# A change to a kernel

A Trainium2 kernel in Tile. Each change is traced through the code before it is run; then its result is given, and at the end why.

## The inputs

From the reference program:

~~~python
D_MODEL = 1024
BATCH = 1
SEQ = 2048
DEPTH = 1
GRID_W = 64
CTX_LEN = 256
N_MOD = 6
H_ATTN = 8
KV_ATTN = 2
HD_ATTN = 64
GQA_GROUP = H_ATTN // KV_ATTN
ATTN_WIDTH = H_ATTN * HD_ATTN
KV_WIDTH = KV_ATTN * HD_ATTN
ROPE_THETA = 10000.0
ROPE_PAIRS_AXIS = HD_ATTN // 4
Q_BLOCK = 128
H_GDN = 4
DK_GDN = 128
DV_GDN = 128
GDN_QK = H_GDN * DK_GDN
GDN_QKV_WIDTH = H_GDN * (2 * DK_GDN + DV_GDN)
GDN_WIDTH = H_GDN * DV_GDN
GDN_CHUNK = 64
SHORT_CONV = 3
MIX_WIDTH = ATTN_WIDTH + GDN_WIDTH
IN_SPLITS = (ATTN_WIDTH, KV_WIDTH, KV_WIDTH, GDN_QKV_WIDTH, GDN_WIDTH, H_GDN, H_GDN, H_GDN, H_GDN)
IN_WIDTH = ATTN_WIDTH + 2 * KV_WIDTH + GDN_QKV_WIDTH + GDN_WIDTH + 4 * H_GDN
D_FF = 2816
FFN_CONV = 3
EPS = 1e-6
kernel_name = "hymba_style_attn_gdn_dit_block"
_drawn_inputs = setup_inputs
def setup_inputs(seed: int = 0) -> dict:
    key = jax.random.key(seed)
    ks = jax.random.split(key, 24)
    f32 = jnp.float32
    L = DEPTH
    def normal(k, shape, scale):
        return scale * jax.random.normal(k, shape, f32)
    def gain(k, shape):
        return 1.0 + 0.05 * jax.random.normal(k, shape, f32)
    a_log = jnp.log(jax.random.uniform(ks[12], (2, L, H_GDN), f32, 1.0, 16.0))
    dt = jnp.exp(jax.random.uniform(ks[13], (2, L, H_GDN), f32, float(np.log(1e-3)), float(np.log(1e-1))))
    dt_bias = dt + jnp.log(-jnp.expm1(-dt))
    return {
        "x": normal(ks[0], (BATCH, SEQ, D_MODEL), 1.0),
        "c": normal(ks[1], (BATCH, D_MODEL), 1.0),
        "ctx": normal(ks[2], (BATCH, CTX_LEN, D_MODEL), 1.0),
        "c_ctx": normal(ks[3], (D_MODEL,), 1.0),
        "w_mod": normal(ks[4], (L, D_MODEL, N_MOD * D_MODEL), 0.5 * D_MODEL ** -0.5),
        "b_mod": normal(ks[5], (L, N_MOD * D_MODEL), 0.02),
        "norm1_g": gain(ks[6], (L, D_MODEL)),
        "w_in": normal(ks[7], (L, D_MODEL, IN_WIDTH), D_MODEL ** -0.5),
        "q_norm_g": gain(ks[8], (L, HD_ATTN)),
        "k_norm_g": gain(ks[9], (L, HD_ATTN)),
        "attn_out_g": gain(ks[10], (L, ATTN_WIDTH)),
        "conv_qkv_w": normal(ks[11], (L, SHORT_CONV, GDN_QKV_WIDTH), SHORT_CONV ** -0.5),
        "a_log_f": a_log[0],
        "a_log_b": a_log[1],
        "dt_bias_f": dt_bias[0],
        "dt_bias_b": dt_bias[1],
        "gdn_norm_g": gain(ks[14], (L, DV_GDN)),
        "w_out": normal(ks[15], (L, MIX_WIDTH, D_MODEL), MIX_WIDTH ** -0.5),
        "norm2_g": gain(ks[16], (L, D_MODEL)),
        "w_up": normal(ks[17], (L, D_MODEL, 2 * D_FF), D_MODEL ** -0.5),
        "ffn_conv_w": normal(ks[18], (L, FFN_CONV, 2 * D_FF), FFN_CONV ** -0.5),
        "ffn_conv_b": normal(ks[19], (L, 2 * D_FF), 0.02),
        "w_down": normal(ks[20], (L, D_FF, D_MODEL), D_FF ** -0.5),
        "final_norm_g": gain(ks[21], (D_MODEL,)),
    }
def setup_inputs(seed=0):
    import zlib
    import numpy as np
    out = dict(_drawn_inputs(seed))
    spreads = {}
    factors = {'ctx': 5.204,
     'norm1_g': 4.635,
     'q_norm_g': 8.0,
     'k_norm_g': 8.0,
     'attn_out_g': 25.66,
     'a_log_f': 3.335,
     'gdn_norm_g': 7.881,
     'norm2_g': 3.79,
     'ffn_conv_b': 8.0}
    for name, (base, spread) in spreads.items():
        noise = np.random.default_rng([zlib.crc32(name.encode()), seed]).standard_normal(out[name].shape)
        drawn = base * np.exp(spread * noise) if base else spread * noise
        out[name] = jnp.asarray(drawn.astype(out[name].dtype))
    for name, factor in factors.items():
        out[name] = (out[name] * factor).astype(out[name].dtype)
    return out
~~~

## The kernel

This version passes the check below. Parts that the changes do not touch are left out, as marked.

~~~python
import re
from contextlib import ExitStack, contextmanager
import numpy as np
import concourse.bass as bass
import concourse.tile as tile
from concourse import mybir
from concourse._compat import with_exitstack
F32 = mybir.dt.float32
F32R = mybir.dt.float32r
F16 = mybir.dt.float16
BF16 = mybir.dt.bfloat16
AF = mybir.ActivationFunctionType
ALU = mybir.AluOpType
AX = mybir.AxisListType.X
PSUM = bass.MemoryType.PSUM
DRAM = bass.MemoryType.DRAM
P = 128
D = 1024
KT = D // P
T = 2048
TC = 256
NCH = T // 512
NTT = T // P
NCC = TC // P
NCK = NCC + NTT
HD = 64
HA = 8
KV = 2
HG = 4
NG = 12
DFF = 2816
NJ = DFF // P
# ... lines 33 to 38 left out
RINGS = dict(s=3, o=1, g=4, p=4, hp=2, lp=2, ht=2, lt=1, q=2, h=4, fa=1, at=1, fb=2, tT=1, tk=1, st=2, t=2, fin=1)
# ... lines 40 to 43 left out
XB, LATER, KVW, DTB, PEC = 13, 3, 10.0, 5, 4.0
ADDG, LOG = (2, 3, 7), (0, 1, 2, 4)
HI, LO = 5, 17
C_C, C_CC, C_BM, C_N1, C_N2, C_FN, C_CQ, C_FC, C_FB = 0, 8, 16, 64, 72, 80, 88, 124, 256
C_END = 300
# ... lines 49 to 54 left out
def host_constants():
# ... lines 56 to 58 left out
    parts = [
# ... lines 60 to 106 left out
class Lazy:
# ... lines 108 to 113 left out
    def __getitem__(self, idx):
        idx = idx if isinstance(idx, tuple) else (idx,)
        shape, box = [], []
        for d, n in enumerate(self.shape):
            i = idx[d] if d < len(idx) else slice(None)
            a, b, _ = i.indices(n) if isinstance(i, slice) else (i, i + 1, 1)
# ... lines 120 to 129 left out
    def bitcast(self, dtype):
        return self._next(self.shape, lambda x: x.bitcast(dtype), dtype=dtype)
# ... lines 132 to 138 left out
        self.free, self.made, self.given = [0.0] * bufs, {}, {}
# ... lines 140 to 157 left out
class Plan:
# ... lines 159 to 168 left out
    def tile(self, pool, shape, dtype, tag, name, bufs):
        ring = self.rings.setdefault((id(pool), tag), Ring(bufs))
        root = Root(name, lambda: pool.tile(shape, dtype, tag=tag, name=name, bufs=bufs), ring, psum=any(pool is x for x in self.psum))
        return Lazy(root, shape, dtype)
# ... lines 173 to 256 left out
    def order(self, weights):
# ... lines 258 to 274 left out
        for o in ops:
            how, w, *ahead = weights[o.track]
            rest = level[o.idx] / top[o.track] if how == "path" else 1.0 - o.done / self.spent[o.track]
# ... lines 278 to 297 left out
        for _ in range(n):
# ... lines 299 to 353 left out
class Direct:
    def __init__(self, nc):
        self.PE, self.V, self.S, self.G, self.SY = nc.tensor, nc.vector, nc.scalar, nc.gpsimd, nc.sync
    def tile(self, pool, shape, dtype, tag, name, bufs):
        return pool.tile(shape, dtype, tag=tag, name=name, bufs=bufs)
    @contextmanager
    def group(self):
        yield
# ... lines 362 to 368 left out
):
    nc = tc.nc
    V, S, G, PE, SY = nc.vector, nc.scalar, nc.gpsimd, nc.tensor, nc.sync
    const = ctx.enter_context(tc.tile_pool(name="const", bufs=1))
    dram = ctx.enter_context(tc.tile_pool(name="dram", bufs=1, space=DRAM))
# ... lines 374 to 381 left out
    x1c = dram.tile([P, KT, T + 2], F32, name="x1c")
    h2c = dram.tile([NCH, P, KT, 512], F32, name="h2c")
    hcd = dram.tile([P, 2, KT, TC], F32, name="hcd")
    rsc = dram.tile([2, NCK, HG, 12, 3, P], BF16, name="rsc")
    cols = const.tile([P, C_END], F32, name="cols")
    SY.dma_start(out=cols, in_=cols_d)
    k32 = const.tile([P, K_TLF], F32, name="k32")
    SY.dma_start(out=k32, in_=k32_d[:, 0:K_TLF])
# ... lines 390 to 393 left out
    mod2 = const.tile([P, 32], F32, name="mod2")
    aff2 = const.tile([P, 8], F32, name="aff2")
    p12 = ExitStack()
    c1 = p12.enter_context(tc.tile_pool(name="c1", bufs=1, side="right"))
# ... lines 398 to 401 left out
    def rsqrt_pool(out, in_, n, scale, G=G):
        sh = list(out.shape)
        G.tensor_scalar(out=out, in0=in_, scalar1=scale, scalar2=EPS, op0=ALU.mult, op1=ALU.add)
        G.tensor_tensor(out=out, in0=out, in1=mhalf.broadcast_to(sh), op=ALU.pow)
    def rep_rstd(e, ps_pool, ps_tag, ps_bufs, rs_pool, rs_bufs, ps, w, tag):
        n, m = (w + P - 1) // P, min(P, w)
        rc = e.tile(rs_pool, [P, 2 * n], F32, "nrc", f"nrc_{tag}", rs_bufs)
        e.V.tensor_scalar(out=rc[:m], in0=ps[:m, :2 * n], scalar1=1.0 / D, scalar2=EPS, op0=ALU.mult, op1=ALU.add)
        e.G.tensor_tensor(out=rc[:m], in0=rc[:m], in1=mhalf[:m].broadcast_to([m, 2 * n]), op=ALU.pow)
        rs = e.tile(ps_pool, [P, 512], F32, ps_tag, f"nrs_{tag}", ps_bufs)
        dg = e.tile(rs_pool, [P, n, m], F32, "ndg", f"ndg_{tag}", rs_bufs)
        for i in range(n):
            t = min(m, w - i * P)
            e.V.tensor_scalar(out=dg[:m, i, :t], in0=ident[:m, m - t:m], scalar1=rc[:m, 2 * i:2 * i + 1], scalar2=None,
                              op0=ALU.mult)
        e.PE.matmul(out=rs[:, :w], lhsT=ones[:m, :], rhs=dg[:m].rearrange("p a b -> p (a b)")[:, :w], start=True,
                    stop=True)
        return rs[:, :w]
    def square_sum(pool, acc, x, k, tag):
        if k == 0:
            S.activation(out=acc, in_=x, func=AF.Square)
        else:
            sq = pool.tile([P, acc.shape[1]], F32, tag="nsq", name=f"nsq_{tag}_{k}", bufs=2)
            S.activation(out=sq, in_=x, func=AF.Square)
            V.tensor_tensor(out=acc, in0=acc, in1=sq, op=ALU.add)
    def norm_sums(ps_pool, ps_tag, acc, w, tag):
        ps = ps_pool.tile([P, 512], F32, tag=ps_tag, name=f"nps_{tag}")
        for i, a in enumerate(range(0, w, P)):
            b = min(a + P, w)
            a = min(a, max(b - P, 0))
            PE.matmul(out=ps[:b - a, 2 * i:2 * i + 2], lhsT=acc[:, a:b], rhs=ones[:, 0:2], start=True, stop=True)
        return ps
    def norm_stats(sq_pool, ps_pool, rs_pool, x, w, tag):
        acc = sq_pool.tile([P, w], F32, tag="nacc", name=f"nacc_{tag}")
        for k in range(KT):
            square_sum(sq_pool, acc, x[:, k, :], k, tag)
        ps = norm_sums(ps_pool, "nps", acc, w, tag)
        return rep_rstd(Direct(nc), ps_pool, "nps", 1, rs_pool, 2, ps, w, tag)
    def prods(ps, hi_l, lo_l, hi_r, lo_r, n, first=True, last=True):
# ... lines 441 to 446 left out
    def split_ring(pool, src, kt, nm, bufs=3):
        raw = pool.tile([P, 8, P], F32, tag="raw", name=f"raw_{nm}", bufs=2)
        SY.dma_start(out=raw[:, :kt], in_=src)
        ws = pool.tile([P, 2, 8, P], F32R, tag="ws", name=f"ws_{nm}", bufs=bufs)
        S.copy(out=ws[:, 0, :kt], in_=raw[:, :kt])
        G.tensor_tensor(out=ws[:, 1, :kt], in0=raw[:, :kt], in1=ws[:, 0, :kt].bitcast(F32), op=ALU.subtract)
        return ws
# ... lines 454 to 456 left out
    pst = p1.enter_context(tc.tile_pool(name="pst", bufs=2, space=PSUM, reuse_waits="tile"))
    psn = p1.enter_context(tc.tile_pool(name="psn", bufs=1, space=PSUM, reuse_waits="tile"))
    pq = ExitStack()
    xp = pq.enter_context(tc.tile_pool(name="xp", bufs=XB, side="right", reuse_waits="tile"))
    np_ = pq.enter_context(tc.tile_pool(name="np", bufs=1, side="right", reuse_waits="tile"))
    def load_w(e, src, nm_):
        ws = []
        for k in range(KT):
            if k % 2 == 0:
                raw = e.tile(xp, [P, 2, 256], F32, "x", f"raw_{nm_}{k}", XB)
# ... lines 467 to 473 left out
        ps = e.tile(ps1, [P, 512], F32, "pp", f"pq_{nm_}", 3)
# ... lines 475 to 486 left out
        e.SY.dma_start(out=t12, in_=rope_d[:, 4 * c:4 * c + 4])
        gv = rows[:, ro:ro + 64]
        e.G.tensor_tensor(out=t12[:, :, 0, :], in0=t12[:, :, 0, :],
                        in1=gv.unsqueeze(1).broadcast_to([P, 4, 64]), op=ALU.mult)
# ... lines 491 to 501 left out
        e.S.activation(out=sq, in_=pv, func=AF.Square)
        ss = e.tile(wk, [P, 4], F32, "ss", f"hss_{nm_}", 3)[:, :nh]
        e.V.tensor_reduce(out=ss, in_=sq, axis=AX, op=ALU.add)
        rsqrt_pool(ss, ss, nh, 1.0 / HD, G=e.G)
        y = e.tile(wk, [P, 4, HD], F32, "hn", f"hn_{nm_}", 2)[:, :nh, :]
        e.V.tensor_tensor(out=y, in0=pv, in1=ss.unsqueeze(2).broadcast_to([P, nh, HD]), op=ALU.mult)
# ... lines 508 to 516 left out
        e.V.tensor_tensor(out=a, in0=y, in1=t12[:, i, 0, :].unsqueeze(1).broadcast_to([P, nh, HD]), op=ALU.mult)
        e.V.tensor_tensor(out=a, in0=a, in1=b, op=ALU.add)
        return a
    def put(e, wk, a, nh, nm_, dst):
        st = e.tile(wk, [P, 4, 2, HD], F32R, "st", f"st_{nm_}", 3)[:, :nh]
        e.S.copy(out=st[:, :, 0, :], in_=a)
        e.V.tensor_tensor(out=st[:, :, 1, :], in0=a, in1=st[:, :, 0, :].bitcast(F32), op=ALU.subtract)
        def fin():
            pt = e.tile(pst, [P, 512], F32, "pt", f"pt_{nm_}", 2)
# ... lines 526 to 534 left out
    def front(plan, wk):
        V, S, G, PE, SY = plan.V, plan.S, plan.G, plan.PE, plan.SY
# ... lines 537 to 564 left out
        def stats(i, x):
            w = TC if i < 0 else 512
            ps = mk(psn, [P, 512], F32, "nps", f"nps_a{i}", 1)
            acc = mk(np_, [P, w], F32, "nacc", f"nacc_a{i}", 1)
# ... lines 569 to 589 left out
        S.activation(out=sil, in_=cols[:, 0:16].rearrange("p (b k) -> p k b", b=2), func=AF.Silu)
        mps = mk(pst, [P, 512], F32, "pt", "mps", 2)
        for nb in range(4):
# ... lines 593 to 595 left out
            for kp in range(KT // 2):
# ... lines 597 to 599 left out
                last = len(plan.ops) - 1
# ... lines 601 to 607 left out
            for j in range(4):
                cb = 4 * nb + j
                PE.transpose(out=mps[:, 2 * cb:2 * cb + 2], in_=row[:, j * P:(j + 1) * P], identity=ident[:2, :2])
        rs = stats(0, x)
        V.tensor_tensor(out=mod1, in0=mps[:, 0:32].rearrange("p (a b) -> p a b", b=2),
                        in1=cols[:, C_BM:C_BM + 16].unsqueeze(2).broadcast_to([P, 16, 2]), op=ALU.add)
        V.tensor_scalar(out=aff1, in0=mod1[:, 8:16, :], scalar1=1.0, scalar2=None, op0=ALU.add)
        V.tensor_tensor(out=aff1, in0=aff1, in1=cols[:, C_N1:C_N1 + 8].unsqueeze(2).broadcast_to([P, 8, 2]),
                        op=ALU.mult)
        plan.gate = last
        plan.track = "w"
        SY.dma_start(out=rows, in_=rows_d.partition_broadcast(P))
        wkv = []
        for k in range(KT):
            raw = mk(xp, [P, 272], F32, "x", f"raw_kv{k}", XB)
# ... lines 623 to 649 left out
        for i in range(NCH):
# ... lines 651 to 655 left out
            if i + 1 < NCH:
                x, rs = xn, stats(i + 1, xn)
# ... lines 658 to 660 left out
        rs = stats(-1, x)
# ... lines 662 to 678 left out
    with tc.tile_pool(name="wk", bufs=2, reuse_waits="tile") as wk:
        hl, ab, rows, sil, ws = front(Plan(tc, ps1, pst, psn), wk)
# ... lines 681 to 695 left out
    def decay_setup():
# ... lines 697 to 699 left out
        with tc.tile_pool(name="dp", bufs=1, side="right", reuse_waits="tile") as dp:
# ... lines 701 to 752 left out
                r = dp.tile([P, NCK, 8], F32, tag="rest", name=f"rest_{nm}")
# ... lines 754 to 763 left out
        with tc.tile_pool(name="dr", bufs=1, side="right", reuse_waits="tile") as dp:
            b16 = dp.tile([P, P], BF16, name="b16")
            V.tensor_copy(out=b16, in_=ident)
            for d in range(2):
                rt = dp.tile([n4, 12, 3, P], BF16, tag="rt", name=f"rt{d}")
                G.memset(rt, 1.0)
                for nm, sets in (("off", ((0, 0, 1.0), (1, 1, -1.0), (2, 0, 1.0))),
                                 ("loc", ((1, 1, -1.0), (2, 0, 1.0))), ("gbl", ((0, 0, 1.0),))):
                    for j in range(3):
                        pt = pst.tile([P, 1024], BF16, tag="pb", name=f"rtp{d}{nm}{j}")
# ... lines 774 to 783 left out
    rp = rpx.enter_context(tc.tile_pool(name="rp", bufs=1, reuse_waits="tile"))
    def load_g(blk):
        ws = rp.tile([P, 2, KT, P], F32R, tag="ws", name=f"ws_g{blk}", bufs=2)
        for kh in range(2):
            raw = rp.tile([P, 4, P], F32, tag="raw", name=f"raw_g{blk}_{kh}", bufs=3)
# ... lines 789 to 793 left out
    with tc.tile_pool(name="zp", bufs=2, reuse_waits="tile") as zp_:
# ... lines 795 to 811 left out
    with ExitStack() as pg:
# ... lines 813 to 815 left out
        tp = pg.enter_context(tc.tile_pool(name="tp", bufs=2, reuse_waits="tile"))
        def tokens_front(blk, y, ck0, nt, nm):
# ... lines 818 to 820 left out
            pt = pst.tile([P, 512], F32, tag="pt", name=f"pt_{nm}")
# ... lines 822 to 860 left out
        mps2 = psn.tile([P, 512], F32, tag="nps", name="mps2")
        def mod_piece(cb):
            parts = []
            for kh in range(2):
                w = rp.tile([P, 4, P], F32, tag="raw", name=f"wm2_{cb}_{kh}", bufs=3)
                SY.dma_start(out=w, in_=wm2[cb, :, 4 * kh:4 * kh + 4, :])
                G.tensor_tensor(out=w, in0=w, in1=sil[:, 4 * kh:4 * kh + 4, 0:1].broadcast_to([P, 4, P]), op=ALU.mult)
                acc = tp.tile([P, P], F32, tag="wacc", name=f"wacc_{cb}_{kh}", bufs=2)
# ... lines 869 to 871 left out
            PE.matmul(out=mps2[:, 2 * cb:2 * cb + 2], lhsT=parts[0], rhs=ones[:, 0:2], start=True, stop=True)
        def conv(blk, c, u, w):
            y = up.tile([P, 512], F32, tag="y", name=f"y{blk}_{c}", bufs=YB)[:, :w]
            for j in range(3):
                cw = cols[:, C_CQ + 3 * blk + j:C_CQ + 3 * blk + j + 1]
# ... lines 877 to 880 left out
            S.activation(out=y, in_=y, func=AF.Silu)
            return blk, y, 0 if c < 0 else NCC + 4 * c, w // P, f"{blk}_{c}"
        fronts, backs = [], []
        mods = list(range(32))
        def drain(n):
            while len(backs) > (n if blk < 8 else 0):
                backs.pop(0)()
            while len(fronts) > n:
                b = tokens_front(*fronts.pop(0))
                if b:
                    backs.append(b)
        for blk in range(NG):
# ... lines 893 to 896 left out
            for c in ([-1] if blk >= 4 else []) + list(range(NCH)):
                h_, w = ((hc[:, 0], hc[:, 1]), TC) if c < 0 else (hl[c], 512)
                ps = ps1.tile([P, 512], F32, tag="pp", name=f"pg_{blk}_{c}")
                prods(ps[:, :w], lambda k: ws[:, 0, k, :], lambda k: ws[:, 1, k, :],
                      lambda k: h_[0][:, k, :], lambda k: h_[1][:, k, :], KT)
                u = up.tile([P, 514], F32, tag="u", name=f"u_{blk}_{c}", bufs=UB)
                S.copy(out=u[:, 1:1 + w], in_=ps[:, :w])
                if c <= 0:
                    G.memset(u[:, 0:1], 0.0)
                else:
                    S.copy(out=u[:, 0:1], in_=before[:, 512:513])
                    S.copy(out=before[:, 513:514], in_=u[:, 1:2])
                    fronts.append(conv(blk, c - 1, before, 512))
                if c in (-1, NCH - 1):
                    G.memset(u[:, 1 + w:2 + w], 0.0)
                    fronts.append(conv(blk, c, u, w))
                before = u
                drain(1 if (blk, c) < (NG - 1, 2) else 0)
                if mods and not 4 <= blk < 8:
                    mod_piece(mods.pop(0))
        drain(0)
        drain(0)
        V.tensor_tensor(out=mod2, in0=mps2[:, 0:64].rearrange("p (a b) -> p a b", b=2)[:, :, 0],
                        in1=cols[:, C_BM + 16:C_BM + 48], op=ALU.add)
        V.tensor_scalar(out=aff2, in0=mod2[:, 16:24], scalar1=1.0, scalar2=None, op0=ALU.add)
        V.tensor_tensor(out=aff2, in0=aff2, in1=cols[:, C_N2:C_N2 + 8], op=ALU.mult)
    rpx.close()
    p1.close()
    pc = ExitStack()
    c2 = pc.enter_context(tc.tile_pool(name="c2", bufs=1, side="right", reuse_waits="tile"))
# ... lines 927 to 930 left out
    G.dma_start(out=kb, in_=kb_d[:, 0:B_ER])
    G.dma_start(out=er, in_=kb_d[0:12, B_ER:B_END])
    G.dma_start(out=lv16, in_=k32_d[:, K_LV:K_END])
    for h in range(HG):
        V.tensor_copy(out=i16[:, h * P:(h + 1) * P], in_=ident)
# ... lines 936 to 947 left out
    def attention(plan):
        V, S, G, PE, SY = plan.V, plan.S, plan.G, plan.PE, plan.SY
# ... lines 950 to 964 left out
        loaded.append(len(plan.ops) - 1)
        vst = plan.tile(ak, [P, NCK, KV, VW], F16, "vst", "vst", 1)
        vtop = plan.tile(ak, [P, KV], F32, "vtop", "vtop", 1)
        def values():
            raw = plan.tile(ap, [P, NCK, KV * HD], F32, "p", "vraw", RINGS["p"])
            G.dma_start(out=raw, in_=vsc.rearrange("c p x -> p c x"))
            vm = plan.tile(ak, [P, KV], F32, "vm", "vm", 1)
            for g in range(KV):
                V.tensor_reduce(out=vm[:, g:g + 1], in_=raw[:, :, g * HD:(g + 1) * HD], axis=mybir.AxisListType.XY,
                                op=ALU.max, apply_absolute_value=True)
            pt = psum("vmt", "g")
            PE.transpose(out=pt[:KV, :P], in_=vm, identity=ident)
            mt = plan.tile(ak, [KV, 1], F32, "vmt", "vm1", 1)
            V.tensor_reduce(out=mt, in_=pt[:KV, :P], axis=AX, op=ALU.max)
# ... lines 979 to 985 left out
            for g in range(KV):
                x = raw[:, :, g * HD:(g + 1) * HD]
                V.tensor_scalar(out=x, in0=x, scalar1=vi[:, g:g + 1], scalar2=None, op0=ALU.mult)
                S.copy(out=vst[:, :, g, 0:HD], in_=x)
                V.tensor_tensor(out=vst[:, :, g, HD + 1:2 * HD + 1], in0=x, in1=vst[:, :, g, 0:HD], op=ALU.subtract)
                V.tensor_copy(out=vst[:, :, g, HD:HD + 1], in_=ones[:, 0:NCK].unsqueeze(2))
        for qb in range(NTT):
            oacc = plan.tile(aq, [P, 512], F32, "oacc", f"oacc_{qb}", 2)
            for hd in range(HA):
                g = hd // (HA // KV)
                nm = f"{qb}_{hd}"
                pr = plan.tile(ap, [P, NCK, P], F32, "p", f"p_{nm}", RINGS["p"])
                mx = plan.tile(aq, [P, len(pieces)], F32, "mx", f"mx_{nm}", 4)
                for j, (a, b) in enumerate(pieces):
                    w = (b - a) * P
                    sps = psum(f"sc_{nm}_{j}", "s")
                    with plan.group():
                        for f in range(2):
                            PE.matmul(out=sps[:, :w], lhsT=qt[:, f, hd, :], rhs=kst[:, a:b, g, :],
# ... lines 1005 to 1011 left out
                if (qb, hd) == (0, 0):
                    values()
                if hd == 0 and qb + 1 < NTT:
# ... lines 1015 to 1021 left out
                for a, b in EXPS:
                    if b > HI:
                        S.copy(out=hp[:, max(a, HI):b], in_=pr[:, max(a, HI):b])
                ht = plan.tile(ap, [P, NCK, P], F16, "ht", f"ht_{nm}", RINGS["ht"])
                SY.dma_start_transpose(out=ht, in_=hp.rearrange("p c t -> p (c t)"))
                for eng, a, b in [(G, a, min(a + GLO, LO)) for a in range(0, LO, GLO)] + [(V, LO, NCK)]:
                    if a < b:
                        eng.tensor_tensor(out=lp[:, a:b], in0=pr[:, a:b], in1=hp[:, a:b], op=ALU.subtract)
                lt = plan.tile(ap, [P, NCK, P], F16, "lt", f"lt_{nm}", RINGS["lt"])
                SY.dma_start_transpose(out=lt, in_=lp.rearrange("p c t -> p (c t)"))
                hq = hd % (HA // KV)
                if hq == 0:
                    ops = psum(f"ops_{nm}", "o")
                c1 = hq * (HD + 1)
                for f, t in enumerate((ht, lt)):
                    for c0 in range(0, NCK, 6):
                        with plan.group():
                            for c in range(c0, c0 + 6):
                                PE.matmul(out=ops[:, c1:c1 + HD + 1], lhsT=t[:, c, :], rhs=vst[:, c, g, 0:HD + 1],
                                          start=f == 0 and c == 0, stop=f == 1 and c == NCK - 1)
                                if f == 0:
                                    PE.matmul(out=ops[:, c1:c1 + HD], lhsT=t[:, c, :],
                                              rhs=vst[:, c, g, HD + 1:2 * HD + 1], start=False, stop=False)
                if hq == HA // KV - 1:
# ... lines 1046 to 1048 left out
                    V.scalar_tensor_tensor(out=oacc[:, (hd - (HA // KV) + 1) * HD:(hd + 1) * HD].rearrange("p (h x) -> p h x", h=(HA // KV)),
# ... lines 1050 to 1065 left out
    def delta(plan, d):
        V, S, G, PE, SY = plan.V, plan.S, plan.G, plan.PE, plan.SY
        s0 = None
        ys = [None]
        for l in range(1, 7):
            y = plan.tile(gh, [P, 512], F16, f"y{d}{l}", f"y{d}{l}", 1)
            V.tensor_copy(out=y, in_=i16)
            ys.append(y)
# ... lines 1074 to 1076 left out
        for step in range(NCK):
            ck = chunk_of(d, step)
            nm = f"{d}_{step}"
            lat = ck >= NCC
            last = step == NCK - 1
# ... lines 1082 to 1093 left out
            def bank(n_):
                return plan.tile(psa, [P, 512], F32, "g", f"{n_}_{nm}", RINGS["g"])
            def f32t(n_):
                ring, bufs = FT[n_]
                return plan.tile(gf, [P, 512], F32, f"{ring}{d}", f"{n_}_{nm}", bufs)
            def f16t(n_):
                return plan.tile(gh, [P, 512], F16, f"h{d}", f"{n_}_{nm}", RINGS["h"])
# ... lines 1101 to 1127 left out
            S.copy(out=lh, in_=db)
# ... lines 1129 to 1134 left out
            G.tensor_tensor(out=ll, in0=db, in1=lh, op=ALU.subtract)
            pt = bank("pt0")
            with plan.group():
                for h in range(HG):
                    PE.matmul(out=pt[:, hs[h]], lhsT=tt[:, hs[h]], rhs=i1, start=True, stop=True)
            S.copy(out=t, in_=pt)
            for l in range(1, 7):
# ... lines 1142 to 1165 left out
                S.copy(out=half(t, b, 1 - d), in_=cols_of(pa[:, 0:256], b))
                S.copy(out=half(tt, b, d), in_=cols_of(pa[:, 256:512], b))
            it = f16t("it")
            V.tensor_tensor(out=it, in0=i16, in1=t, op=ALU.subtract)
# ... lines 1170 to 1200 left out
            if s0 is not None:
# ... lines 1202 to 1215 left out
            S.copy(out=vn, in_=pv)
            if not last:
# ... lines 1218 to 1222 left out
                if s0 is None:
# ... lines 1224 to 1227 left out
            if lat:
# ... lines 1229 to 1234 left out
                if first:
                    ot = f32t("o")
                    S.copy(out=ot, in_=po)
                    SY.dma_start(out=o_l[lt], in_=ot)
                else:
                    ot = plan.tile(gf, [P, 512], F32, f"fin{d}", f"fin_{nm}", RINGS["fin"])
# ... lines 1241 to 1243 left out
            if not last:
                s0 = s1
            yield
# ... lines 1247 to 1249 left out
    for step in range(NCK):
        for d in range(2):
            plan.track = f"d{d}"
            next(both[d])
    plan.issue(dict(a=("work", 1.0), d0=("path", DW), d1=("path", DW, STAG)))
    p2.close()
    pc.close()
    p12.close()
    p3 = ExitStack()
    w3 = p3.enter_context(tc.tile_pool(name="w3", bufs=1, reuse_waits="tile"))
    psn = p3.enter_context(tc.tile_pool(name="psn3", bufs=1, space=PSUM, reuse_waits="tile"))
    pt3 = p3.enter_context(tc.tile_pool(name="pt3", bufs=2, space=PSUM, reuse_waits="tile"))
    ps3 = p3.enter_context(tc.tile_pool(name="ps3", bufs=5, space=PSUM, reuse_waits="tile"))
    hp3 = p3.enter_context(tc.tile_pool(name="hp3", bufs=1, side="right", reuse_waits="tile"))
    def load_h2(pool, tag, bufs, tb):
        h2 = hp3.tile([P, 2, KT, 512], F32R, tag="h2", name=f"h2_{tb}")
        for k in range(KT):
            raw = pool.tile([P, 512], F32, tag=tag, name=f"h2raw_{tb}_{k}", bufs=bufs)
            SY.dma_start(out=raw, in_=h2c[tb, :, k, :])
            S.copy(out=h2[:, 0, k, :], in_=raw)
            V.tensor_tensor(out=h2[:, 1, k, :], in0=raw, in1=h2[:, 0, k, :].bitcast(F32), op=ALU.subtract)
        return h2
    def output(plan, x3, s3, ol3):
        V, S, G, PE, SY = plan.V, plan.S, plan.G, plan.PE, plan.SY
# ... lines 1274 to 1277 left out
        def mixed(tb, i, ol):
            lt = 4 * tb + i
            raw = mk(s3, [P, 3, 512], F32, "oraw", f"oraw_{lt}", 4)
            for j, src in enumerate((oat, osm, zsc)):
                SY.dma_start(out=raw[:, j, :], in_=src[lt])
            oa, og, oz = raw[:, 0, :], raw[:, 1, :], raw[:, 2, :]
# ... lines 1284 to 1297 left out
            def turn():
                for j, src in enumerate((oa, og)):
                    pt = mk(pt3, [P, 512], F32, "pt", f"pto_{lt}_{j}", 2)
                    with plan.group():
                        for k in range(4):
                            PE.transpose(out=pt[:, k * P:(k + 1) * P], in_=src[:, k * P:(k + 1) * P], identity=ident)
                    hi, lo = (ol[:, f, 4 * j:4 * j + 4, i * P:(i + 1) * P] for f in range(2))
                    pv = pt.rearrange("p (k t) -> p k t", k=4)
                    S.copy(out=hi, in_=pv)
                    V.tensor_tensor(out=lo, in0=pv, in1=hi.bitcast(F32), op=ALU.subtract)
            return turn
        def weights(tb, cb):
            raw = mk(w3, [P, 8, P], F32, "raw", f"raw_o{tb}_{cb}", 2)
            SY.dma_start(out=raw, in_=wo[cb])
            ws = mk(w3, [P, 2, 8, P], F32R, "ws", f"ws_o{tb}_{cb}", 3)
            S.copy(out=ws[:, 0], in_=raw)
            G.tensor_tensor(out=ws[:, 1], in0=raw, in1=ws[:, 0].bitcast(F32), op=ALU.subtract)
            return ws
        def normed(xv, tb):
            acc = mk(s3, [P, 512], F32, "nacc", f"nacc_b{tb}", 2)
            S.activation(out=acc, in_=xv[:, 0, :], func=AF.Square)
            for k in range(1, KT):
                sq = mk(s3, [P, 512], F32, "nsq", f"nsq_b{tb}_{k}", 2)
                S.activation(out=sq, in_=xv[:, k, :], func=AF.Square)
                V.tensor_tensor(out=acc, in0=acc, in1=sq, op=ALU.add)
            yield
            ps = mk(psn, [P, 512], F32, "nps", f"nps_b{tb}", 1)
            for j in range(4):
                PE.matmul(out=ps[:, 2 * j:2 * j + 2], lhsT=acc[:, j * P:(j + 1) * P], rhs=ones[:, 0:2], start=True,
                          stop=True)
            rs = rep_rstd(plan, psn, "nps", 1, s3, 2, ps, 512, f"b{tb}")
            for k in range(KT):
                V.scalar_tensor_tensor(out=xv[:, k, :], in0=xv[:, k, :], scalar=aff2[:, k:k + 1], in1=rs,
                                       op0=ALU.mult, op1=ALU.mult)
                S.activation(out=xv[:, k, :], in_=xv[:, k, :], func=AF.Identity, bias=mod2[:, 8 + k:9 + k])
# ... lines 1333 to 1335 left out
        h2_l = [plan.wrap(h2c[i], [P, KT, 512], F32) for i in range(NCH)]
        h2 = None
        nxt = new_ol(order[0])
        wts = [(tb, cb) for tb in order for cb in range(KT)]
        ready = []
        for i in range(4):
            turn = mixed(order[0], i, nxt)
            if i == 1:
                ready.append(weights(*wts.pop(0)))
            turn()
        pend = None
        for n, tb in enumerate(order):
# ... lines 1348 to 1351 left out
            for cb in range(KT):
                SY.dma_start(out=xv[:, cb, :], in_=xt[tb][:, cb, :])
                if wts:
                    ready.append(weights(*wts.pop(0)))
                ws = ready.pop(0)
                ps = mk(ps3, [P, 512], F32, "pp", f"po_{tb}_{cb}", 5)
                for k in range(KT):
                    with plan.group():
                        PE.matmul(out=ps, lhsT=ws[:, 0, k, :], rhs=ol[:, 0, k, :], start=k == 0, stop=False)
                        PE.matmul(out=ps, lhsT=ws[:, 0, k, :], rhs=ol[:, 1, k, :], start=False, stop=False)
                        PE.matmul(out=ps, lhsT=ws[:, 1, k, :], rhs=ol[:, 0, k, :], start=False, stop=k == KT - 1)
                    if k == KT // 2:
                        plan.gate = len(plan.ops) - 1
                V.scalar_tensor_tensor(out=xv[:, cb, :], in0=ps, scalar=mod2[:, cb:cb + 1], in1=xv[:, cb, :],
                                       op0=ALU.mult, op1=ALU.add)
                if cb % 2:
                    SY.dma_start(out=x1c[:, cb - 1:cb + 1, 1 + tb * 512:1 + (tb + 1) * 512], in_=xv[:, cb - 1:cb + 1, :])
                if n + 1 < len(order):
                    if cb % 2:
                        turn()
                    else:
                        turn = mixed(order[n + 1], cb // 2, nxt)
                if cb == 1 and pend:
                    next(pend)
                if cb == 3 and pend:
                    next(pend, None)
                if cb == 4 and n + 1 == len(order):
                    h2 = mk(hp3, [P, 2, KT, 512], F32R, "h2", "h2_0", 1)
                    for k in range(KT):
                        raw = mk(s3, [P, 512], F32, "osq", f"h2raw_0_{k}", 2)
                        SY.dma_start(out=raw, in_=h2_l[0][:, k, :])
                        S.copy(out=h2[:, 0, k, :], in_=raw)
                        V.tensor_tensor(out=h2[:, 1, k, :], in0=raw, in1=h2[:, 0, k, :].bitcast(F32), op=ALU.subtract)
            pend = normed(xv, tb)
        next(pend)
        next(pend, None)
        plan.keep([h2])
        plan.issue(dict(o=("work", 1.0)))
        return h2.get()
    with ExitStack() as p3a:
        x3 = p3a.enter_context(tc.tile_pool(name="x3", bufs=2, reuse_waits="tile"))
        s3 = p3a.enter_context(tc.tile_pool(name="s3", bufs=2, reuse_waits="tile"))
        ol3 = p3a.enter_context(tc.tile_pool(name="ol3", bufs=2, reuse_waits="tile"))
        h2 = output(Plan(tc, psn, pt3, ps3), x3, s3, ol3)
        zc = s3.tile([P, KT], F32, name="zc", bufs=1)
        G.memset(zc, 0.0)
        SY.dma_start(out=x1c[:, :, 0], in_=zc)
        SY.dma_start(out=x1c[:, :, T + 1], in_=zc)
    h4p = p3.enter_context(tc.tile_pool(name="h4p", bufs=1, reuse_waits="tile"))
    hd4 = p3.enter_context(tc.tile_pool(name="hd4", bufs=1, reuse_waits="tile"))
    s4 = p3.enter_context(tc.tile_pool(name="s4", bufs=2, reuse_waits="tile"))
    def finish(x2, tb, cut, rs, ks=range(KT)):
        c0, c1 = cut
        for k in ks:
            V.scalar_tensor_tensor(out=x2[:, k, c0:c1], in0=x2[:, k, c0:c1], scalar=cols[:, C_FN + k:C_FN + k + 1], in1=rs,
                                   op0=ALU.mult, op1=ALU.mult)
            if k % 4 == 3:
# ... lines 1409 to 1509 stand in the diff
def weight_blocks(w, n):
    k, m = w.shape
    return np.ascontiguousarray(w.reshape(k // P, P, m // n, n).transpose(2, 1, 0, 3))
def lay_out(x, c, ctx, c_ctx, w_mod, b_mod, norm1_g, w_in, q_norm_g, k_norm_g, attn_out_g, conv_qkv_w,
            a_log_f, a_log_b, dt_bias_f, dt_bias_b, gdn_norm_g, w_out, norm2_g, w_up, ffn_conv_w,
            ffn_conv_b, w_down, final_norm_g):
    k32, kb, rope = host_constants()
    w_in = w_in[0]
    wkv = np.concatenate([w_in[:, 512:768], w_in[:, 2816:2832]], axis=1)
    conv = conv_qkv_w[0].reshape(3, NG, P).transpose(2, 1, 0).reshape(P, NG * 3)
    perm = np.arange(2 * NJ).reshape(2, NJ).T.reshape(-1)
    fconv = ffn_conv_w[0].reshape(3, 2 * NJ, P)[:, perm].transpose(2, 1, 0).reshape(P, 2 * NJ * 3)
    cols = np.concatenate(
        [col_tiles(c[0]), col_tiles(c_ctx), col_tiles(b_mod[0]), col_tiles(norm1_g[0]), col_tiles(norm2_g[0]),
         col_tiles(final_norm_g), conv, fconv, ffn_conv_b[0].reshape(2 * NJ, P)[perm].T], axis=1)
    rows = np.concatenate([q_norm_g[0], k_norm_g[0], attn_out_g[0], gdn_norm_g[0], a_log_f[0], a_log_b[0],
                           dt_bias_f[0], dt_bias_b[0]])
    wmb = weight_blocks(w_mod[0], P)
    return dict(
        xt=np.ascontiguousarray(x[0].reshape(NCH, 512, KT, P).transpose(0, 3, 2, 1)),
        ct=np.ascontiguousarray(ctx[0].reshape(TC, KT, P).transpose(2, 1, 0)),
        cols=np.ascontiguousarray(cols), rows=rows, k32=k32, kb=kb, rope=rope,
        wm1=weight_blocks(w_mod[0][:, :2 * D], 512), wm2=np.ascontiguousarray(wmb[16:]),
        wig=weight_blocks(w_in[:, 768:2304], P), wiq=weight_blocks(w_in[:, 0:512], 256),
        wiz=weight_blocks(w_in[:, 2304:2816], 256), wikv=weight_blocks(wkv, 272)[0],
        wo=weight_blocks(w_out[0], P), wu=np.ascontiguousarray(weight_blocks(w_up[0], P)[perm]),
        wd=weight_blocks(w_down[0], P),
    )
_ORDER = ["xt", "ct", "cols", "rows", "k32", "kb", "rope", "wm1", "wm2", "wig", "wiq", "wiz", "wikv", "wo", "wu", "wd"]
def kernel(**inputs):
    import concourse.bacc as bacc
    from concourse.bass_utils import run_bass_kernel_spmd
    nc = bacc.Bacc("TRN2", target_bir_lowering=False, num_devices=1)
    laid = lay_out(**{k: np.asarray(v) for k, v in inputs.items()})
    arrays, args = {}, []
    for name in _ORDER:
        a = np.ascontiguousarray(laid[name])
        arrays[f"in_{name}"] = a
        args.append(nc.dram_tensor(f"in_{name}", a.shape, mybir.dt.from_np(a.dtype), kind="ExternalInput").ap())
    out = nc.dram_tensor("out_0", (NCH, P, KT, 514), F32, kind="ExternalOutput").ap()
    with tile.TileContext(nc, schedule_with_timeline_sim=True) as tc:
        kernel_body(tc, *args, out)
    r = run_bass_kernel_spmd(nc, [arrays], core_ids=[0])
    o = r.results[0]["out_0"]
    parts = [o[i][:, :, (1 if i == 0 else 0):(513 if i == NCH - 1 else 512)] for i in range(NCH)]
    full = np.concatenate(parts, axis=2)
    return np.ascontiguousarray(full.transpose(2, 1, 0)).reshape(1, T, D)
~~~

## The check

Each version is built for the chip and then run in the instruction-level simulator with its race detector on. The run must end, and the outputs must be finite and agree with the reference within bounds. A version can fail by a data race, a semaphore race, a deadlock, NaN or inf, wrong values, a read of memory that it has not written, or a refusal by the build. The simulator fills memory that was never written with NaN and refuses most reads of bytes that still belong to an earlier tile. Tile gives a tile its slot at its first write; tiles of one tag take their slots in the order in which the code first writes them, while other ready work may be reordered; a deadlock over slots is found when the kernel is built.

## Change 1, to the kernel above

~~~diff
--- before.py
+++ after.py
@@ -1409,101 +1409,160 @@
                 SY.dma_start(out=out[tb, :, k - 3:k + 1, c0:c1], in_=x2[:, k - 3:k + 1, c0:c1])
     carry = s4.tile([P, 2 * NJ, 2], F32, name="carry", bufs=1)
     G.memset(carry, 0.0)
-    pend = None
+    parts = [(a, min(8, NJ - a)) for a in range(0, NJ, 8)]
+    units = []
     for tb in range(NCH):
+        units += [("u", tb, b, 0, KT) for b in range(2 * NJ)]
+        units += [("d", tb, cb, a, n) for cb in range(KT) for a, n in parts]
+    raws, made = {}, {}
+    def fetch(u):
+        if u < len(units):
+            how, tb, b, a, n = units[u]
+            raws[u] = w3.tile([P, 8, P], F32, tag="raw", name=f"raw_{how}{tb}_{b}_{a}", bufs=2)
+            SY.dma_start(out=raws[u][:, :n], in_=wu[b] if how == "u" else wd[b, :, a:a + n, :])
+    def leading(u):
+        if u < len(units):
+            how, tb, b, a, n = units[u]
+            made[u] = w3.tile([P, 2, 8, P], F32R, tag="ws", name=f"ws_{how}{tb}_{b}_{a}", bufs=3)
+            S.copy(out=made[u][:, 0, :n], in_=raws[u][:, :n])
+    def rest(u):
+        if u < len(units):
+            n = units[u][4]
+            V.tensor_tensor(out=made[u][:, 1, :n], in0=raws[u][:, :n], in1=made[u][:, 0, :n].bitcast(F32),
+                            op=ALU.subtract)
+            del raws[u]
+            fetch(u + 2)
+    def last_norm(x2, tb):
+        acc = s4.tile([P, 512], F32, tag="nacc", name=f"nacc_f{tb}")
+        for k in range(KT):
+            square_sum(s4, acc, x2[:, k, 0:512], k, f"f{tb}")
+            yield
+        ps = norm_sums(psn, "nps", acc, 512, f"f{tb}")
+        yield
+        rs = rep_rstd(Direct(nc), psn, "nps", 1, s4, 2, ps, 512, f"f{tb}")
+        yield
+        for k in range(0, KT, 2):
+            finish(x2, tb, (0, 512), rs, range(k, k + 2))
+            yield
+    halves = {}
+    def after_up(tb, b, ps):
         W = 514 if tb == NCH - 1 else 512
-        cuts = [(0, 258), (258, 514)] if W > 512 else [(0, 512)]
-        if h2 is None:
-            h2 = load_h2(s4, "pc", 3, tb)
-        hid = []
-        for j in range(NJ):
-            halves = []
-            for f in range(2):
-                b = 2 * j + f
-                ws = split_ring(w3, wu[b], KT, f"u{tb}_{b}")
+        ue = s4.tile([P, 516], F32, tag="ue", name=f"ue_{tb}_{b}", bufs=3)
+        G.tensor_copy(out=ue[:, 0:2], in_=carry[:, b, :])
+        S.copy(out=ue[:, 2:514], in_=ps)
+        if tb < NCH - 1:
+            G.tensor_copy(out=carry[:, b, :], in_=ue[:, 512:514])
+        else:
+            G.memset(ue[:, 514:516], 0.0)
+        yield
+        cv = s4.tile([P, 514], F32, tag="cv", name=f"cv_{tb}_{b}", bufs=3)
+        fw = [cols[:, C_FC + 3 * b + i:C_FC + 3 * b + i + 1] for i in range(3)]
+        V.tensor_scalar(out=cv[:, :W], in0=ue[:, 0:W], scalar1=fw[0], scalar2=cols[:, C_FB + b:C_FB + b + 1],
+                        op0=ALU.mult, op1=ALU.add)
+        for i in (1, 2):
+            V.scalar_tensor_tensor(out=cv[:, :W], in0=ue[:, i:i + W], scalar=fw[i], in1=cv[:, :W],
+                                   op0=ALU.mult, op1=ALU.add)
+        halves[b % 2] = cv
+        yield
+        if b % 2:
+            gt, vl = halves[0], halves[1]
+            S.activation(out=gt[:, :W], in_=gt[:, :W], func=AF.Silu)
+            V.tensor_tensor(out=vl[:, :W], in0=gt[:, :W], in1=vl[:, :W], op=ALU.mult)
+            hd = hd4.tile([P, 2, 514], F32R, tag="hid", name=f"hid_{tb}_{b // 2}", bufs=NJ)
+            S.copy(out=hd[:, 0, :W], in_=vl[:, :W])
+            V.tensor_tensor(out=hd[:, 1, :W], in0=vl[:, :W], in1=hd[:, 0, :W].bitcast(F32), op=ALU.subtract)
+            hids.append(hd)
+    with tc.manual_schedule():
+        for u in range(2):
+            fetch(u)
+        for u in range(2):
+            leading(u)
+            rest(u)
+        post, pend = iter(()), None
+        for u, (how, tb, b, a, n) in enumerate(units):
+            W = 514 if tb == NCH - 1 else 512
+            cuts = [(0, 258), (258, 514)] if W > 512 else [(0, 512)]
+            last = (tb, b) == (NCH - 1, KT - 1) and how == "d"
+            next(post, None)
+            leading(u + 2)
+            next(post, None)
+            rest(u + 2)
+            next(post, None)
+            if how == "u":
+                if b == 0:
+                    hids = []
+                ws = made.pop(u)
                 ps = ps3.tile([P, 512], F32, tag="pp", name=f"pu_{tb}_{b}")
                 prods(ps, lambda k: ws[:, 0, k, :], lambda k: ws[:, 1, k, :],
                       lambda k: h2[:, 0, k, :], lambda k: h2[:, 1, k, :], KT)
-                ue = s4.tile([P, 516], F32, tag="ue", name=f"ue_{tb}_{b}", bufs=3)
-                G.tensor_copy(out=ue[:, 0:2], in_=carry[:, b, :])
-                S.copy(out=ue[:, 2:514], in_=ps)
-                if tb < NCH - 1:
-                    G.tensor_copy(out=carry[:, b, :], in_=ue[:, 512:514])
-                else:
-                    G.memset(ue[:, 514:516], 0.0)
-                cv = s4.tile([P, 514], F32, tag="cv", name=f"cv_{tb}_{b}", bufs=3)
-                fw = [cols[:, C_FC + 3 * b + i:C_FC + 3 * b + i + 1] for i in range(3)]
-                V.tensor_scalar(out=cv[:, :W], in0=ue[:, 0:W], scalar1=fw[0], scalar2=cols[:, C_FB + b:C_FB + b + 1],
-                                op0=ALU.mult, op1=ALU.add)
-                for i in (1, 2):
-                    V.scalar_tensor_tensor(out=cv[:, :W], in0=ue[:, i:i + W], scalar=fw[i], in1=cv[:, :W],
-                                           op0=ALU.mult, op1=ALU.add)
-                halves.append(cv)
-            gt, vl = halves
-            S.activation(out=gt[:, :W], in_=gt[:, :W], func=AF.Silu)
-            V.tensor_tensor(out=vl[:, :W], in0=gt[:, :W], in1=vl[:, :W], op=ALU.mult)
-            hd = hd4.tile([P, 2, 514], F32R, tag="hid", name=f"hid_{tb}_{j}", bufs=NJ)
-            S.copy(out=hd[:, 0, :W], in_=vl[:, :W])
-            G.tensor_tensor(out=hd[:, 1, :W], in0=vl[:, :W], in1=hd[:, 0, :W].bitcast(F32), op=ALU.subtract)
-            hid.append(hd)
-            if j == 1 and pend:
-                pend()
-        h2 = None
-        x2 = h4p.tile([P, KT, 514], F32, tag="x2", name=f"x2_{tb}")
-        for cb in range(KT):
-            pss_ = [ps3.tile([P, 512], F32, tag="pp", name=f"pdn_{tb}_{cb}_{i}") for i in range(len(cuts))]
-            parts = [(a, min(8, NJ - a)) for a in range(0, NJ, 8)]
+                post = after_up(tb, b, ps)
+                if pend and b >= 4:
+                    next(pend, None)
+                continue
             def down(i, a, n, ws):
                 c0, c1 = cuts[i]
                 prods(pss_[i][:, :c1 - c0], lambda k: ws[:, 0, k, :], lambda k: ws[:, 1, k, :],
-                      lambda k: hid[a + k][:, 0, c0:c1], lambda k: hid[a + k][:, 1, c0:c1], n,
+                      lambda k: hids[a + k][:, 0, c0:c1], lambda k: hids[a + k][:, 1, c0:c1], n,
                       first=a == 0, last=a + n == NJ)
-            def split_down(a, n):
-                return split_ring(w3, wd[cb, :, a:a + n, :], n, f"d{tb}_{cb}_{a}")
-            xp_ = s4.tile([P, 514], F32, tag="pc", name=f"x1p_{tb}_{cb}", bufs=3)
-            SY.dma_start(out=xp_[:, :W], in_=x1c[:, cb, tb * 512:tb * 512 + W])
             def gated(i):
                 c0, c1 = cuts[i]
-                V.scalar_tensor_tensor(out=x2[:, cb, c0:c1], in0=pss_[i][:, :c1 - c0],
-                                       scalar=mod2[:, 24 + cb:25 + cb], in1=xp_[:, c0:c1], op0=ALU.mult, op1=ALU.add)
+                V.scalar_tensor_tensor(out=x2[:, b, c0:c1], in0=pss_[i][:, :c1 - c0],
+                                       scalar=mod2[:, 24 + b:25 + b], in1=xp_[:, c0:c1], op0=ALU.mult, op1=ALU.add)
             def squares(i):
                 c0, c1 = cuts[i]
-                square_sum(s4, accs[i], x2[:, cb, c0:c1], cb, f"fin{i}")
+                square_sum(s4, accs[i], x2[:, b, c0:c1], b, f"fin{i}")
             def reps(i, ps):
                 return rep_rstd(Direct(nc), *((pt3, "pt", 2) if i else (psn, "nps", 1)), s4, 2, ps, cuts[i][1] - cuts[i][0], f"fin{i}")
-            if tb == NCH - 1 and cb == 0:
-                accs = [s4.tile([P, c1 - c0], F32, tag="nacc", name=f"nacc_fin{c0}") for c0, c1 in cuts]
-            if (tb, cb) == (NCH - 1, KT - 1):
-                ws = [split_down(a, n) for a, n in parts]
-                w = [c1 - c0 for c0, c1 in cuts]
-                with tc.manual_schedule():
-                    for p, w_ in zip(parts, ws):
-                        down(0, *p, w_)
-                    gated(0)
-                    squares(0)
-                    down(1, *parts[0], ws[0])
-                    ps = norm_sums(psn, "nps", accs[0], w[0], "fin0")
-                    down(1, *parts[1], ws[1])
-                    rs = reps(0, ps)
-                    finish(x2, tb, cuts[0], rs, range(0, 4))
-                    down(1, *parts[2], ws[2])
-                    gated(1)
-                    squares(1)
-                    ps = norm_sums(pt3, "pt", accs[1], w[1], "fin1")
-                    finish(x2, tb, cuts[0], rs, range(4, KT))
-                    rs = reps(1, ps)
-                    finish(x2, tb, cuts[1], rs)
-            else:
-                for a, n in parts:
-                    ws = split_down(a, n)
-                    for i in range(len(cuts)):
-                        down(i, a, n, ws)
-                for i in range(len(cuts)):
-                    gated(i)
+            if a == 0:
+                if b == 0:
+                    x2 = h4p.tile([P, KT, 514], F32, tag="x2", name=f"x2_{tb}")
                     if tb == NCH - 1:
-                        squares(i)
-        def pend(x2=x2, tb=tb):
-            finish(x2, tb, (0, 512), norm_stats(s4, psn, s4, x2[:, :, 0:512], 512, f"f{tb}"))
+                        accs = [s4.tile([P, c1 - c0], F32, tag="nacc", name=f"nacc_fin{c0}") for c0, c1 in cuts]
+                    else:
+                        h2 = hp3.tile([P, 2, KT, 512], F32R, tag="h2", name=f"h2_{tb + 1}")
+                pss_ = [ps3.tile([P, 512], F32, tag="pp", name=f"pdn_{tb}_{b}_{i}") for i in range(len(cuts))]
+                xp_ = s4.tile([P, 514], F32, tag="pc", name=f"x1p_{tb}_{b}", bufs=3)
+                SY.dma_start(out=xp_[:, :W], in_=x1c[:, b, tb * 512:tb * 512 + W])
+                tails = []
+            if last:
+                tails.append((a, n, made.pop(u)))
+                if a + n < NJ:
+                    continue
+                for p in tails:
+                    down(0, *p)
+                gated(0)
+                squares(0)
+                down(1, *tails[0])
+                ps = norm_sums(psn, "nps", accs[0], cuts[0][1] - cuts[0][0], "fin0")
+                down(1, *tails[1])
+                rs = reps(0, ps)
+                finish(x2, tb, cuts[0], rs, range(0, 4))
+                down(1, *tails[2])
+                gated(1)
+                squares(1)
+                ps = norm_sums(pt3, "pt", accs[1], cuts[1][1] - cuts[1][0], "fin1")
+                finish(x2, tb, cuts[0], rs, range(4, KT))
+                rs = reps(1, ps)
+                finish(x2, tb, cuts[1], rs)
+                continue
+            ws = made.pop(u)
+            for i in range(len(cuts)):
+                down(i, a, n, ws)
+            if a == parts[1][0] and tb < NCH - 1:
+                raw = s4.tile([P, 512], F32, tag="pc", name=f"h2raw_{tb + 1}_{b}", bufs=3)
+                SY.dma_start(out=raw, in_=h2c[tb + 1, :, b, :])
+                S.copy(out=h2[:, 0, b, :], in_=raw)
+                V.tensor_tensor(out=h2[:, 1, b, :], in0=raw, in1=h2[:, 0, b, :].bitcast(F32), op=ALU.subtract)
+            if a + n == NJ:
+                def post_down(b=b, gated=gated, squares=squares, tb=tb, n=len(cuts)):
+                    for i in range(n):
+                        gated(i)
+                        if tb == NCH - 1:
+                            squares(i)
+                    yield
+                post = post_down()
+                if b == KT - 1:
+                    pend = last_norm(x2, tb)
     p3.close()
 def col_tiles(v):
     return np.ascontiguousarray(v.reshape(-1, P).T)
~~~

### Trace

1. Hunk by hunk.
 - `units` is a flat list: per `tb`, 44 "u" units, then 24 "d" units (8 `cb` × 3 parts of 8, 8, 6).
 - `fetch`/`leading`/`rest` replace `split_ring` and touch w3 tags "raw" (2) and "ws" (3). The low half moves from G to V.
 - `last_norm` is the old `pend` as a generator: tags "nacc", "nsq", "nps", "nrc", "ndg", and x2.
 - `after_up` holds the ue/cv/hid work as a generator, run from the next unit.
 - The main loop sits inside `tc.manual_schedule()`. `gated` and `squares` are called later, through `post_down`.
 - h2 of `tb + 1` is loaded during the down phase, through tag "pc" (3).

2. Weight rings. Does `leading(u + 2)` need a slot that is still in use? At trip u=0, ws_0 and ws_1 are made and ws_2 takes the third slot. At u=1, ws_3 takes slot 0, whose matmuls were issued at u=0. At the last block, `tails` holds L-3, L-2 and L-1. ws of L-1 was made at u=L-3 into the slot of L-4, whose matmuls were already issued, and `if u < len(units)` stops any further one. Three slots suffice.

3. Raw ring. raw_0 and raw_1 are fetched. `rest(0)` reads raw_0, deletes it and fetches raw_2 into its slot. In the loop, `rest(u + 2)` reads raw_(u+2) before `fetch(u + 4)`. The last part has n=6, and writes and reads all use `:n`. This closes.

4. `after_up` for b=43 of a `tb`: are all 22 hid tiles present before `down`? Unit "d", cb 0, a=0 calls `next(post, None)` three times before `down`. The third call runs `hids.append(hd)`, giving `hids[21]`. `hids = []` is run at the next b=0 "u" unit, after the downs. `after_up` takes tb, b and ps as parameters, so those are frozen at the call. Its computed `W` is local as well. This closes.

5. h2 with one slot: the first write of h2_(tb+1) is in the unit with a=8, cb=0, after all 44 up products of `tb` have been issued. All eight k rows are written, one per cb. In tag "pc", the order is x1p_b, h2raw_b, x1p_(b+1), with x1p_b read by the post at the start of the next block. Three slots leave no cycle.

6. `post_down`: which values does it use? It is created at the unit where `a + n == NJ` and first advanced by `next(post, None)` in the following unit. Its defaults freeze b, gated, squares, tb and n. The body calls `gated(i)`, and `gated` itself has only the parameter `i`: `V.scalar_tensor_tensor(out=x2[:, b, c0:c1], in0=pss_[i]..., scalar=mod2[:, 24 + b:25 + b], in1=xp_[...])` and `c0, c1 = cuts[i]`. There b, cuts, pss_, xp_ and x2 are variables of the enclosing body, read when `gated` is called. The default `b=b` belongs to `post_down` and does not reach inside `gated`.

7. Run by hand, tb=0. Unit d, cb=0, a=16 sets post. In the next unit the `for` has already bound b=1. `cuts` is recomputed, and only then does `next(post)` run. pss_ and xp_ are still those of cb 0, because they are rebound later, under `if a == 0`. So cb 0's sums go to x2[:, 1] with gate column mod2[:, 25]. cb=1 goes to row 2, and so on, with cb=6 going to row 7. cb=7's post runs in unit u of tb=1 with b=0, so row 0 receives it. Every row is written, but each holds the wrong channel block with the wrong gate. The values are finite and wrong.

8. tb=2, cb=7. The next unit is ("u", 3, 0, ...). `W = 514 if tb == NCH - 1` now holds, so `cuts` is [(0, 258), (258, 514)]. The frozen n is 1, so only `gated(0)` runs, and it writes x2_2[:, 0, 0:258]. No other post writes row 0 of x2_2. Columns 258:512 of row 0 are not written in x2_2.

9. Who reads them? `pend = last_norm(x2, 2)` was set with x2_2. It is advanced from b >= 4 of tb=3, and its first piece is `square_sum(s4, acc, x2[:, 0, 0:512], 0, "f2")`. The activation reads 512 columns, 254 of them never written in this tile. h4p has bufs=1, so those bytes last held x2_1. Its row 0 was fully written at 0:512 under step 7, with tb=1's cuts still (0, 512) when tb becomes 2. This is a read of bytes that still belong to an earlier tile.

10. tb=3 afterwards. cb=0's post runs with b=1, so `square_sum(..., accs[i], x2[:, 1, ...], 1, ...)` takes the `else` branch. `V.tensor_tensor(out=acc, in0=acc, in1=sq)` then reads accs[0] and accs[1] before any write, since the k == 0 branch never runs. Row 0 of x2_3 also stays unwritten: posts write rows 1 to 7, and the final block's direct `gated(0)` with b=7 rewrites row 7. `finish` then reads row 0. These are two more reads of the same kind.

11. Remaining places. `last_norm` needs about 14 advances and gets 40 (b=4..43), so x2 is free before the next down phase. Tag "nps" with one slot: `rc` reads ps before rs is first written. "pp" with 5 slots holds at most two old and two new banks. The carry accesses keep their order on G. The moved subtraction runs on V with SBUF operands, which is legal.

12. Weighing. The late-bound `b` and `cuts` are certain on every schedule, because they are fixed in Python while tracing. Wrong values arise first in the data, but they are only seen when the outputs are compared. The read of x2_2 row 0, columns 258:512, stops the run earlier, and the unwritten accumulators follow. A builder that itself rejects the read of an unwritten accumulator is possible but is not shown. The forecast is a read of memory that still holds another tile's data.

Verdict before the run: it reads memory that it has not written, or goes out of bounds (chance of passing: 2 in 100).

### Result

The version read memory that it had not written, or went out of bounds.

~~~text
RuntimeError: Attempt to read data for sbuf tensor x2_2_36491 (id: 3628) accessed memory that's potentially conflicting with
  - x2_1_33947 (line 1518, id: 3354)
~~~

## Trying a fix

Steps 6 to 9 found this fault. The message's `x2_2` (id 3628) is the tile whose row 0 lacks columns 258:512; `x2_1` (id 3354, line 1518) last held those bytes. `gated` and `squares` both need their own `b` and `cuts`, frozen at definition.

~~~diff
--- before.py
+++ after.py
@@ -1505,9 +1505,9 @@
                       lambda k: hids[a + k][:, 0, c0:c1], lambda k: hids[a + k][:, 1, c0:c1], n,
                       first=a == 0, last=a + n == NJ)
-            def gated(i):
+            def gated(i, b=b, cuts=cuts):
                 c0, c1 = cuts[i]
                 V.scalar_tensor_tensor(out=x2[:, b, c0:c1], in0=pss_[i][:, :c1 - c0],
                                        scalar=mod2[:, 24 + b:25 + b], in1=xp_[:, c0:c1], op0=ALU.mult, op1=ALU.add)
-            def squares(i):
+            def squares(i, b=b, cuts=cuts):
                 c0, c1 = cuts[i]
                 square_sum(s4, accs[i], x2[:, b, c0:c1], b, f"fin{i}")
~~~

Each deferred call now writes its own row with its own cut, so rows 0 to 7 are filled before `last_norm`, and `squares` starts both accumulators at `b` 0. `pss_`, `xp_` and `x2` may stay late-bound: they change only under `if a == 0`, after the three advances of `post`. No tile or slot is added, and the failing version was built. A race or wrong value hidden behind the stopped run is the remaining risk, and a small one. Chance of passing: 90 in 100.

The patched version passed the check.

The run confirms that the failing read is gone and that the outputs agree; the patched version was not run on a chip. The patch cures the fault and gives up nothing: posts still run one unit late. "`gated` and `squares` both need their own `b` and `cuts`" is too wide: deferred `squares` calls run only within tb=3, where `cuts` keeps its values, so only `b` is needed there.

## Why change 1 failed

A Python function reads an enclosing variable when it is called, and a default on the function that calls it does not change that: the value has to be bound for the helper itself, as by a default or an argument. The check's rule refuses most reads of bytes that still belong to an earlier tile, the one in step 9 included. Before the change both helpers were called in their own iteration, and the deferred `pend` froze `x2` and `tb` as its defaults.

By the code, a chip would be harmed too: channel blocks land in the wrong rows with the wrong gate columns, and stale bytes enter the norm (not run).

The trace in hindsight. Steps 6 to 9 decided it and hold. The result settles which check trips first: the read of x2_2. The later reads in step 10, of `accs` through the `else` branch and of row 0 of x2_3, were not reached in the failing run. The patched version has neither, since the frozen `b` gives k == 0 for block 0 and row 0 is written. Most of the body of `prods` is left out; the finding does not depend on it.

To carry over. When work is deferred into a function or generator that runs in a later loop iteration, check every variable its inner helpers read, not only its own defaults, and run the boundary trip where a recomputed value such as `cuts` changes shape.
